# A change to a kernel

A Trainium2 kernel in raw Bass. Each change is traced through the code before it is run; then its result is given, and at the end why.

## The inputs

From the reference program:

~~~python
D_MODEL = 1024
BATCH = 1
SEQ = 512
DEPTH = 1
CHUNK = 64
BAND_PREV = 8
BAND = (BAND_PREV + 1) * CHUNK
REL_CLIP = 256
N_REL = REL_CLIP + CHUNK
W_A = D_MODEL // 2
HEAD_A = 64
H_A = W_A // HEAD_A
W_B = D_MODEL // 2
HEAD_B = 64
H_B = W_B // HEAD_B
DECAY_LORA = 64
A_LORA = 64
GATE_LORA = 128
D_FF = 4 * D_MODEL
ATT_COLS = 3 * W_A
RWKV_COLS = 3 * W_B + DECAY_LORA + A_LORA + GATE_LORA
GATE_COLS = 2 * D_MODEL
IN_COLS = ATT_COLS + RWKV_COLS + GATE_COLS
RMS_EPS = 1e-6
GN_EPS = HEAD_B * 1e-5
NEG_INF = -1e30
DEPTH_2 = 2
N_EVEN = (DEPTH_2 + 1) // 2
N_ODD = DEPTH_2 // 2
MIX_WIDTH = D_MODEL
HALF = MIX_WIDTH // 2
ML_HEADS = 4
ML_HD = HALF // ML_HEADS
ML_CHUNK = 64
FOX_HEADS = 8
FOX_HD = HALF // FOX_HEADS
FOX_QBLOCK = 128
SSM_HEADDIM = 64
SSM_HEADS = HALF // SSM_HEADDIM
SSM_GROUPS = 2
SSM_HPG = SSM_HEADS // SSM_GROUPS
SSM_STATE = 128
SSM_CONV = 4
SSM_CHUNK = 128
SSM_CONV_CH = HALF + 2 * SSM_GROUPS * SSM_STATE
POOL_WINDOWS = (2, 4, 8, 16)
FFN_CONV = 3
def setup_inputs(seed=0):
    out = dict(first_inputs(seed))
    for name, value in second_inputs(seed + 1).items():
        if name != "x":
            out[name + "_2"] = value
    return out
def setup_inputs(seed=0):
    import zlib
    import numpy as np
    out = dict(_drawn_inputs(seed))
    spreads = {}
    factors = {'ev_ml_norm_2': 8.0,
     'od_conv_b_2': 8.0,
     'od_d_skip_2': 8.0,
     'od_ssm_norm_2': 8.0,
     'od_pool_b_2': 8.0,
     'od_pool_scale_2': 2.824,
     'ffn_conv_b_2': 6.562}
    for name, (base, spread) in spreads.items():
        noise = np.random.default_rng([zlib.crc32(name.encode()), seed]).standard_normal(out[name].shape)
        drawn = base * np.exp(spread * noise) if base else spread * noise
        out[name] = __import__('jax').numpy.asarray(drawn.astype(out[name].dtype))
    for name, factor in factors.items():
        out[name] = (out[name] * factor).astype(out[name].dtype)
    return out
~~~

## The kernel

This version passes the check below. Parts that the changes do not touch are left out, as marked.

~~~python
from contextlib import ExitStack
import numpy as np
import concourse.bass as bass
from concourse import mybir
F32 = mybir.dt.float32
F32R = mybir.dt.float32r
BF16 = mybir.dt.bfloat16
I32 = mybir.dt.int32
ALU = mybir.AluOpType
ACT = mybir.ActivationFunctionType
AX_X = mybir.AxisListType.X
P = 128
T = 512
# ... lines 14 to 18 left out
HEADS = 8
HD = 64
# ... lines 21 to 23 left out
DIAG_PAD = 704
# ... lines 25 to 53 left out
VECTORS = [("pre_mix_g", 8), ("gate_bias", 16), ("shift_mu", 14), ("w0", 4), ("a0", 4), ("k_k", 4),
# ... lines 55 to 60 left out
CONSTANTS = [("ident", 128), ("same_head", 128), ("levels", HD * (LEVELS - 2)),
# ... lines 62 to 69 left out
    at, out = 0, {}
# ... lines 71 to 76 left out
        self.sem, self.base = sem, 0
    def at(self, n):
        return self.base + n
# ... lines 80 to 83 left out
        self.sem, self.n = sem, 0
# ... lines 85 to 88 left out
    def link(self, eng, ins):
        eng.wait_ge(self.sem, self.mark(ins))
UNIT_HALF = UNIT // 2
UNIT_HALVES = [slice(i * UNIT_HALF * P, (i + 1) * UNIT_HALF * P) for i in range(2)]
class Weights:
# ... lines 94 to 105 left out
    def free(self, ins, signal=None, n=0):
# ... lines 107 to 115 left out
    def load(self, sp, upto=None):
# ... lines 117 to 132 left out
    def round_half(self, act, scalar):
# ... lines 134 to 138 left out
        part = UNIT_HALVES[n]
# ... lines 140 to 162 left out
def network(nc, x_t, vectors, constants, rel_rev, stream, bias_line, bias_rows, gate_rows, out_t):
    n_units = stream.shape[0]
    ctx = ExitStack()
    with ctx:
        def sb(name, shape, dt=F32):
            return ctx.enter_context(nc.sbuf_tensor(name, shape, dt))
        def sem(name):
            return ctx.enter_context(nc.semaphore(name))
# ... lines 171 to 201 left out
        ps = ctx.enter_context(nc.psum_tensor("ps", [P, 8, T], F32))
# ... lines 203 to 205 left out
        def c(name, i=0, n=None, rows=P):
            a, m = con_cols[name]
            return con[0:rows, a + i:a + i + (m if n is None else n)]
        ident = c("ident")
        eps_of = {RMS_EPS: c("eps", 0, 1), LN_EPS: c("eps", 1, 1), GN_EPS: c("eps", 2, 1)}
        one = ones[:, 0:1]
        dve_chain = Chain(sem("dve_chain"))
# ... lines 213 to 241 left out
        zero_out = Signal(sem("zero_out"))
        zero_out2 = Signal(sem("zero_out2"))
# ... lines 244 to 254 left out
        V, S, TE, G = nc.vector, nc.scalar, nc.tensor, nc.gpsimd
        def bank(b, a=0, n=T, rows=slice(0, P)):
            return ps[rows, b, a:a + n]
        def tok(k, c0, n=P):
            return slice(c0 * P, c0 * P + n)
        def half(hh):
            return slice(HD * (hh % 2), HD * (hh % 2) + HD)
# ... lines 262 to 309 left out
        def product(pe, n_tiles, n_k, rhs, read, before=None, beside=None, prior=None, late=None):
# ... lines 311 to 403 left out
        def in_pairs(dve, first, second, alone=None, n=KD):
# ... lines 405 to 568 left out
        def ssm_norm():
# ... lines 570 to 576 left out
            def act(a):
# ... lines 578 to 581 left out
                for t in range(4):
                    a.wait_ge(norm_dve.sem, norm_dve.at(t + 3))
                    S.activation(ssm_split[:, 0, t, :], w[:, YS + t, :], ACT.Copy).then_inc(norm_high.sem, 1)
# ... lines 585 to 613 left out
        def split_rows(dve, rows, n, tile, j, rest, rounded, done=None):
            left, part = w[0:n, rest, :], w[0:n, rounded, 0:256].bitcast(BF16)
# ... lines 616 to 651 left out
        def stage_qkv():
# ... lines 653 to 658 left out
            def _(pe):
                def unit_blocks(m, k):
                    return (wts.split[:, m, h, k * P:(k + 1) * P] for h in range(2))
# ... lines 662 to 672 left out
                def part(m, first):
# ... lines 674 to 727 left out
            def _(act):
# ... lines 729 to 751 left out
                for m in range(AT_FIRST, N):
                    wts.round_high(act, S, m + SPLIT)
                    t = m - AT_FIRST
                    if t < KD:
                        act.wait_ge(norm_dve.sem, norm_dve.at(t + 3))
                        S.activation(xs[:, 0, t, :], w[:, SPARE[t % 2], :], ACT.Copy).then_inc(norm_high.sem, 1)
            @block.vector
            def _(dve):
# ... lines 760 to 774 left out
                V.tensor_copy(line[:, 0:REL_CLIP],
                              w[0:HEADS, 0, 0:1].to_broadcast([HEADS, REL_CLIP])).then_inc(dve_out.sem, 1)
# ... lines 777 to 820 left out
        def stage_band():
# ... lines 822 to 965 left out
            def _(act):
# ... lines 967 to 973 left out
                def copy(p):
                    if p >= 2:
                        act.wait_ge(pe_out2.sem, pe_out2.at(p - 1))
                    for hh in range(2):
                        act.wait_ge(pe_out.sem, pe_out.at(2 * p + hh + 1))
                        S.activation(pt[p % 2][hh][:, 0:width(p)], bank(TURN + hh, 0, width(p)),
                                     ACT.Copy).then_inc(act_out2.sem, 1)
# ... lines 981 to 1013 left out
        R, K, VV, CW, CG = 0, 8, 12, 16, 17
        AA, KK, GG, EE, AT, BO = 26, 30, 34, 38, 42, 46
        LW, CM = (18, 19, 22, 23), (20, 21, 24, 25)
        def stage_rwkv_in():
# ... lines 1018 to 1055 left out
            def keys(act, t):
                act.wait_ge(dve_out.sem, dve_out.at(t + 3))
                S.activation(w[:, KK + t, :], w[:, K + t, :], ACT.Identity, scale=v("k_k", t))
                S.activation(w[:, AT + t, :], w[:, K + t, :], ACT.Square, scale=v("k_k", t)).then_inc(act_out.sem, 1)
# ... lines 1060 to 1070 left out
            def exps(act, t):
# ... lines 1072 to 1080 left out
                S.activation(col[:, 32 + 4 * t:36 + 4 * t], cm[:, P - 1::P], ACT.Copy).then_inc(side_act.sem, 1)
# ... lines 1082 to 1191 left out
            act_out2.close(4)
            side_pe.close(PE_SPREAD)
# ... lines 1194 to 1200 stand in the diff
        def stage_rwkv_chunks():
            z = w[:, ZS, :]
# ... lines 1203 to 1211 stand in the diff
                return 3 if first else 3 - pe_token(g, ch)
# ... lines 1213 to 1219 stand in the diff
                eng.wait_ge(sig[g].sem, sig[g].at(ch * per + n))
            def wait_pe(eng, g, ch, n):
                wait(eng, pe_s, g, ch, n, PE_YZ)
            def wait_dve(eng, g, ch, n):
# ... lines 1224 to 1231 stand in the diff
                return w[rows, UT[g], 256 + i * HD:256 + (i + 1) * HD]
            def xx(g, i, rows):
                return w[rows, XX[g], i * HD:(i + 1) * HD]
            def four(ap):
                return ap.rearrange("p (a t) -> p a t", a=4)
            def wide(m, rows=P):
                return m.unsqueeze(1).to_broadcast([rows, 4, HD])
            def cols(ch):
# ... lines 1240 to 1251 stand in the diff
            GATE_BANK = 3
            FIRST_ROW = len(EARLY_GATES)
            HALF_K = KD // 2
            STAGED_IN = (0, 1, 1, 0)
# ... lines 1256 to 1269 stand in the diff
                        TE.matmul(out, high, xs[:, 0, k, :], start=(k == k0), stop=False)
                        yield
# ... lines 1272 to 1278 left out
                def token_major(g, ch):
                    if ch:
                        wait_act(pe, g, ch - 1, ACT_Y)
                    for j, src in enumerate((KK, K, VV)):
# ... lines 1283 to 1285 left out
                        for a in range(2):
                            ins = TE.transpose(bank(4 * g + j // 2, (j % 2) * 256 + a * P, P),
                                               w[:, src + 2 * g + a, cols(ch)], ident)
# ... lines 1289 to 1324 stand in the diff
                                moved_block(i, r)
                        for r in (UPPER, LOWER):
                            ins = turned_block(g, i, r)
                    ins.then_inc(pe_s[g].sem, 1)
# ... lines 1329 to 1335 stand in the diff
                    wait_act(pe, g, ch, ACT_T if l == 1 else act_level(l - 1))
                    if l == 1:
                        wait_dve(pe, g, ch, DVE_M)
                def level_x(l, g, ch):
                    ready_x(l, g, ch)
# ... lines 1341 to 1352 stand in the diff
                    wait_dve(pe, g, ch, dve_level(l, "x"))
                    for i in range(4):
                        for r in (UPPER, LOWER):
                            ins_t = t_block(l, g, i, r)
                        if i == 0:
                            ready_x(l_x, h, ch)
                        for r in (UPPER, LOWER):
                            ins_x = x_block(h, i, r)
                    ins_t.then_inc(pe_s[g].sem, 1)
                    ins_x.then_inc(pe_s[h].sem, 1)
                def level_u(l, g, ch):
                    wait_dve(pe, g, ch, dve_level(l, "x"))
                    for i in range(4):
# ... lines 1366 to 1432 stand in the diff
                        pe.wait_ge(ready_out.sem, ready_out.at(1))
                        pe.wait_ge(dve_out.sem, dve_out.at(-1))
# ... lines 1435 to 1443 left out
                    for g in range(2):
                        turn(g, ch)
                        for _ in range(AFTER_TURNS[g]):
# ... lines 1447 to 1499 stand in the diff
                    V.tensor_tensor(state(g), state(g), before, ALU.mult)
# ... lines 1501 to 1548 stand in the diff
                            add_u(l - 1)(1, ch)
# ... lines 1550 to 1567 stand in the diff
                    n = ap.shape[-1]
                    return S.activation(ap, ones[:, 0:n], ACT.Copy, scale=0.0)
                def token_major(g, ch):
                    wait_pe(act, g, ch, pe_token(g, ch))
                    S.activation(w[:, BK[g], :], bank(4 * g), ACT.Copy)
                    S.activation(w[:, VTOK, g * 256:(g + 1) * 256], bank(4 * g + 1, 0, 256),
                                 ACT.Copy).then_inc(act_s[g].sem, 1)
                def inverse(g, ch):
# ... lines 1576 to 1606 stand in the diff
                        act.wait_ge(norm_pool.sem, norm_pool.at(1))
                    elif ch == 3:
                        act.wait_ge(*row_done(FIRST_ROW))
                    act.wait_ge(tile_ready.sem, tile_ready.at(ch + 1))
# ... lines 1611 to 1634 stand in the diff
            def _(pool):
                def sum_halves(j):
                    pool.wait_ge(read_act.sem, read_act.at(2 * j + 2))
# ... lines 1638 to 1645 stand in the diff
                    sum_halves(j)
# ... lines 1647 to 1653 stand in the diff
                                 ).then_inc(row_done(FIRST_ROW + j)[0], 16)
# ... lines 1655 to 1657 left out
            zero_out.close(1)
            ready_out.close(2)
            side_pe.close(NT)
            zero_out2.close(1)
# ... lines 1662 to 1665 left out
        def stage_merge():
# ... lines 1667 to 1679 left out
            def part(a):
# ... lines 1681 to 1742 left out
            def _(act):
                def high_in(t):
                    S.activation(mix_split[:, 0, t, :], w[:, t, :], ACT.Copy).then_inc(norm_high.sem, 1)
# ... lines 1746 to 1835 left out
        def stage_linear(n_k, src, mode, out=None, sums=None, before=None, prior=tile_read, scaled=False,
# ... lines 1837 to 1871 left out
            def _(act):
# ... lines 1873 to 1875 left out
                for m in range(KD):
                    wts.round_high(act, S, (block0 + (m + 1) * n_k) // UNIT + SPLIT)
                    if m == 0 and scaled:
                        act.wait_ge(dve_out2.sem, dve_out2.at(1))
                        act.wait_ge(tile_read.sem, tile_read.at(1))
                        S.activation(first_high[:, 0, :], xt(0), ACT.Copy).then_inc(side_act.sem, 1)
# ... lines 1882 to 1945 left out
        def stage_relu2_up(before=None, prior=None):
# ... lines 1947 to 1970 left out
            def _(act):
# ... lines 1972 to 1978 left out
                for m in range(n_tiles):
# ... lines 1980 to 1986 left out
                    S.activation(hidden1[:, 0, m, :], w[:, SQ + m % 2, :], ACT.Copy).then_inc(high_out.sem, 1)
# ... lines 1988 to 2019 left out
        ROWS = 28
        ML_PARTS, FORGET_PARTS = ROWS + 4, ROWS + 5
# ... lines 2022 to 2025 left out
        def stage_even_in():
# ... lines 2027 to 2031 left out
            rows = ((0, 4, "ev_bi"), (4, 4, "ev_bf"), (8, 8, "ev_bff"))
            def row(i, n=8):
# ... lines 2034 to 2056 left out
            def gates_dve(dve, m):
# ... lines 2058 to 2061 left out
                elif m == 4:
# ... lines 2063 to 2065 left out
                    for j, n in ((1, 4), (2, 8)):
                        dve_chain.link(dve, V.tensor_scalar(row(j + 3, n), row(j, n), -1.0, None, ALU.mult))
                        V.tensor_tensor(row(j + 3, n), row(j, n), row(j + 3, n), ALU.max).then_inc(side_dve.sem, 1)
# ... lines 2069 to 2075 left out
                if m == 6:
                    V.tensor_tensor(row(0, 4), row(0, 4), row(1, 4), ALU.subtract).then_inc(side_dve.sem, 1)
# ... lines 2078 to 2080 left out
                elif m in (9, 13):
                    n, first, tile = {9: (8, ROWS + 3, FORGET_PARTS), 13: (4, ROWS, ML_PARTS)}[m]
# ... lines 2083 to 2139 left out
        def stage_even_mix():
# ... lines 2141 to 2157 left out
            def ml_steps(n):
                first = pair_steps(n_pairs - 1)
# ... lines 2160 to 2174 left out
            def own(i):
# ... lines 2176 to 2585 left out
        def stage_conv_ffn_up(layer):
# ... lines 2587 to 2617 left out
            def _(dve):
# ... lines 2619 to 2625 left out
                def join(j):
                    act_gate = w[:, y0 + 4 + j % 2, :]
                    value = w[:, y0 + 2 * j % 4, :]
                    dve.wait_ge(act_out2.sem, act_out2.at(j + 1))
                    dve_chain.link(dve, V.tensor_tensor(act_gate, act_gate, w[:, y0 + (2 * j + 1) % 4, :], ALU.mult))
                    V.tensor_tensor(value, act_gate, value, ALU.mult).then_inc(dve_out.sem, 1)
                    dve.wait_ge(high_out.sem, high_out.at(j + 1))
                    V.tensor_tensor(hidden2[:, 1, j, :], value, hidden2[:, 0, j, :].bitcast(F32),
                                    ALU.subtract).then_inc(low_out.sem, 1)
# ... lines 2635 to 2658 left out
        def stage_odd_in():
# ... lines 2660 to 2707 left out
            def dt_act(act, m):
# ... lines 2709 to 2713 left out
                elif m == 13:
                    act.wait_ge(side_dve.sem, side_dve.at(3))
                    S.activation(col[:, 64:104], bank(5, 32, 40), ACT.Exp).then_inc(falls_out.sem, 1)
                    for n, width in enumerate((T, 2 * P)):
                        act.wait_ge(keys_turned.sem, keys_turned.at(n + 1))
                        S.activation(w[:, BTOK + n, 0:width], bank(6 + n, 0, width), ACT.Copy).then_inc(keys_kept.sem, 1)
            def dt_dve(dve, m):
# ... lines 2721 to 2731 left out
                elif m == 9:
# ... lines 2733 to 2738 left out
                    V.tensor_tensor(drops.rearrange("p (a h) -> p a h", a=2),
                                    c("ident", 0, 8, rows=8).unsqueeze(1).to_broadcast([8, 2, 8]),
                                    drop.unsqueeze(2).to_broadcast([8, 2, 8]), ALU.mult).then_inc(side_dve.sem, 1)
# ... lines 2742 to 2789 left out
            def _(act):
# ... lines 2791 to 2807 left out
                for n, m in enumerate(ODD_ORDER):
# ... lines 2809 to 2811 left out
                    if m >= 12:
                        if n >= 2:
                            act.wait_ge(tile_read.sem, tile_read.at(n - 1))
                        S.activation(padded[0][:, 16:16 + T], bank(n % 4), ACT.Copy).then_inc(act_out.sem, 1)
# ... lines 2816 to 2880 left out
        def stage_ssd():
# ... lines 2882 to 2990 left out
            def _(act):
# ... lines 2992 to 3001 left out
                def high(t):
                    S.activation(pool_split[:, 0, t, :], w[:, PO + t, :], ACT.Copy).then_inc(norm_high.sem, 1)
# ... lines 3004 to 3010 left out
                S.activation(w[:, STATES[0], :], bank(STATE_BANKS[0]), ACT.Copy).then_inc(first_out.sem, 1)
# ... lines 3012 to 3133 left out
def blocks(m):
    k, n = m.shape
    return m.reshape(k // P, P, n // P, P).transpose(2, 0, 1, 3).reshape(-1, P, P)
def weight_stream(a):
# ... lines 3138 to 3146 left out
    up, down, half = a["w_up"][0], a["w_down"][0], FF1 // 2 * P
# ... lines 3148 to 3161 left out
def vector_array(a):
    cols, n = columns(VECTORS)
    out = np.zeros((P, n), np.float32)
    def put(name, m, rows=P):
        at, k = cols[name]
        out[0:rows, at:at + k] = m
# ... lines 3168 to 3199 left out
def constant_array():
    cols, n = columns(CONSTANTS)
    out = np.zeros((P, n), np.float32)
    i = np.arange(P)
    row, colm = i[:, None], i[None, :]
    def put(name, m):
        at, k = cols[name]
        out[:, at:at + k] = m
    put("ident", row == colm)
    put("same_head", row // HD == colm // HD)
    levels = []
    for l in range(LEVELS):
        s = 1 << l
        levels.append((row // (2 * s) == colm // (2 * s)) & (row % (2 * s) >= s) & (colm % (2 * s) < s))
# ... lines 3214 to 3220 stand in the diff
    put("inv_count", np.concatenate([1.0 / np.minimum(t + 1, win) for win in WINDOWS])[None])
    put("eps", np.array([[RMS_EPS, LN_EPS, GN_EPS]]))
    return out
def kernel(**inputs):
    import concourse.bacc as bacc
    from concourse.bass_utils import run_bass_kernel_spmd
    a = {k: np.asarray(m) for k, m in inputs.items()}
# ... lines 3228 to 3238 left out
    rows = nc.dram_tensor("bias_rows", (HEADS, P * (DIAG_PAD + 1)), F32, kind="Internal").ap()
# ... lines 3240 to 3244 left out
~~~

## The check

Each version is built for the chip and then run in the instruction-level simulator with its race detector on. The run must end, and the outputs must be finite and agree with the reference within bounds. A version can fail by a data race, a semaphore race, a deadlock, NaN or inf, wrong values, a read of memory that it has not written, or a refusal by the build. The simulator fills memory that was never written with NaN and refuses most reads of bytes that still belong to an earlier tile.

## Change 1, to the kernel above

~~~diff
--- before.py
+++ after.py
@@ -1194,7 +1194,7 @@
             side_act.close(ACT_EXP + 3)
             side_dve.close(4)
         N4 = (LW[0], LW[2])
-        UT, UF, XX, BK = (EE, EE + 3), (EE + 1, AA + 3), (EE + 2, AA + 2), (AA, AA + 1)
+        UT, XX, BK = (EE, EE + 3), (EE + 2, AA + 2), (AA, AA + 1)
         VTOK = CG
         ZS = CW
         LAST = LEVELS - 1
@@ -1203,9 +1203,10 @@
             pe_s = (pe_out, pe_out2)
             dve_s = (dve_out, dve_out2)
             act_s = (act_out, act_out2)
-            PE_TURN, PE_JOIN, PE_CROSS, PE_G, PE_SA, PE_YZ = 4, 20, 21, 22, 23, 24
-            DVE_U, DVE_M, DVE_JOIN, DVE_CROSS, DVE_Z = 1, 2, 13, 14, 15
-            ACT_TOK, ACT_T, ACT_UD, ACT_G, ACT_SA, ACT_I, ACT_Y = 1, 2, 8, 9, 10, 11, 12
+            TOP = LAST - 1
+            PE_TURN, PE_V, PE_G, PE_SA, PE_Z, PE_Y, PE_YZ = 4, 18, (20, 24), (21, 25), 22, 23, 26
+            DVE_U, DVE_M_ODD, DVE_M, DVE_ZA, DVE_Z = 1, 2, 3, 14, 15
+            ACT_TOK, ACT_T, ACT_G, ACT_SA, ACT_I, ACT_Y = 1, 2, (7, 9), (8, 10), 11, 12
             def pe_token(g, ch):
                 return 2 if (g, ch) == (0, 0) else 1
             def pe_pair(g, ch, first):
@@ -1213,7 +1214,7 @@
             def pe_level(l, part):
                 return 5 + 3 * (l - 1) + "xtu".index(part)
             def dve_level(l, part):
-                return 3 + 2 * (l - 1) + "xu".index(part)
+                return 4 + 2 * (l - 1) + "xu".index(part)
             def act_level(l):
                 return ACT_T + l
             def wait(eng, sig, g, ch, n, per):
@@ -1224,8 +1225,10 @@
                 wait(eng, dve_s, g, ch, n, DVE_Z)
             def wait_act(eng, g, ch, n):
                 wait(eng, act_s, g, ch, n, ACT_Y)
-            def n4(g, i, j, rows=slice(0, P), a=0, n=P):
-                return w[rows, N4[g] + i, j * P + a:j * P + a + n]
+            TO_R, TO_AT = 0, 1
+            def n4(g, i, left, right, r):
+                a = (i // 2) * 256 + (2 * left + right) * HD
+                return w[r, N4[g] + i % 2, a:a + HD]
             def tt(g, i, rows):
                 return w[rows, UT[g], i * HD:(i + 1) * HD]
             def uu(g, i, rows):
@@ -1240,12 +1243,10 @@
                 return slice(ch * P, (ch + 1) * P)
             def state(g):
                 return z[:, 2 * g * HD:2 * (g + 1) * HD].rearrange("p (a d) -> p a d", d=HD)
-            def uf(g, r, a):
-                return w[r, UF[g], :].rearrange("p (a t) -> p a t", a=4)[:, :, a:a + HD]
             UPPER, LOWER = half(0), half(1)
             UNITY = slice(256, 512)
-            MOVED_BANK = BONUS_BANK = 7
-            JOIN_OUT = (LOWER, UPPER)
+            MOVED_BANK, BONUS_BANK = 4, 7
+            HALVES = (UPPER, LOWER)
             def home(g, r):
                 return r if g == 0 else (LOWER if r == UPPER else UPPER)
             u0 = wts.block // UNIT
@@ -1256,14 +1257,13 @@
             AFTER_TURNS = (8, 4)
             def row_done(n):
                 return spilled[n % 4], 16 * (n // 4 + 1)
-            def twice(ap):
-                return ap.unsqueeze(1).to_broadcast([ap.shape[0], 2, HD])
-            def twice_out(r, b, a):
-                return ps[r, b, a:a + 2 * HD].rearrange("p (a d) -> p a d", a=2)
+            def by_bank(ap):
+                return ap.rearrange("p (a b t) -> p b a t", a=2, b=2)
             @block.tensor
             def _(pe):
                 def half_gate(ch):
                     out, k0 = bank(GATE_BANK), HALF_K * (ch % 2)
+                    wait_dve(pe, 0, ch, DVE_M_ODD)
                     for k in range(k0, k0 + HALF_K):
                         last = k == k0 + HALF_K - 1
                         high, low = wts.take(pe)
@@ -1289,36 +1289,40 @@
                     ins.then_inc(pe_s[g].sem, 1)
                 def pairs(first):
                     def step(g, ch):
-                        if first == 2:
-                            wait_act(pe, g, ch, ACT_TOK)
-                        elif ch:
+                        if ch and not first:
                             wait_act(pe, g, ch - 1, ACT_Y)
                             wait_dve(pe, g, ch - 1, DVE_Z)
-                        for j, (left, right) in enumerate(((KK, AT), (KK, R), (K, AT), (K, R))):
-                            for i in (first, first + 1):
-                                t, r = 2 * g + i // 2, half(i)
-                                ins = TE.matmul(bank(4 * g + (i + 2) % 4, j * P, P), w[r, left + t, cols(ch)],
-                                                w[r, right + t, cols(ch)], start=True, stop=True)
+                        for j, left in enumerate((KK, K)):
+                            for h, r in enumerate(HALVES):
+                                for i in (first, first + 1):
+                                    t, own = 2 * g + i // 2, half(i)
+                                    ins = TE.matmul(
+                                        ps[r, 4 * g + 2 + i % 2, (i // 2) * 256 + j * P:(i // 2) * 256 + (j + 1) * P
+                                           ].rearrange("p (a t) -> p a t", a=2),
+                                        w[own, left + t, ch * P + h * HD:ch * P + (h + 1) * HD],
+                                        w[own, R + t:AT + t + 1:AT - R, ch * P + h * HD:ch * P + (h + 1) * HD],
+                                        start=True, stop=True)
                         ins.then_inc(pe_s[g].sem, 1)
                     return step
                 def turned_block(g, i, r):
-                    return TE.matmul(ps[r, 4 * g + 2, i * HD:(i + 1) * HD], uu(g, i, r), c("ident64")[r, :],
+                    return TE.matmul(ps[r, 4 * g + 1, i * HD:(i + 1) * HD], uu(g, i, r), c("ident64")[r, :],
                                      start=(i == 0), stop=False, skip_group_check=True)
                 def moved_block(i, r):
                     TE.matmul(ps[home(1, r), MOVED_BANK, i * HD:(i + 1) * HD], c("ident64")[r, :], uu(1, i, r),
                               start=True, stop=True)
                 def x_block(g, i, r):
-                    return TE.matmul(ps[home(g, r), 4 * g + 1, i * HD:(i + 1) * HD], n4(g, i, 0, r, r.start, HD),
+                    return TE.matmul(ps[home(g, r), 4 * g, i * HD:(i + 1) * HD], n4(g, i, 0, TO_AT, r),
                                      tt(g, i, r), start=True, stop=True)
                 def t_block(l, g, i, r):
                     o = home(g, r)
-                    return TE.matmul(ps[r, 4 * g + 2, i * HD:(i + 1) * HD], uu(g, i, o), xx(g, i, o), start=False,
-                                     stop=(l == LAST - 1), skip_group_check=True)
+                    return TE.matmul(ps[r, 4 * g + 1, i * HD:(i + 1) * HD], uu(g, i, o), xx(g, i, o), start=False,
+                                     stop=(l == TOP - 1), skip_group_check=True)
                 def u_block(g, i, o):
-                    return TE.matmul(ps[o, 4 * g, i * HD:(i + 1) * HD], xx(g, i, o), uu(g, i, o), start=True,
+                    return TE.matmul(ps[o, 4 * g + 2, i * HD:(i + 1) * HD], xx(g, i, o), uu(g, i, o), start=True,
                                      stop=True)
                 def turn(g, ch):
                     wait_dve(pe, g, ch, DVE_U)
+                    wait_act(pe, g, ch, ACT_TOK)
                     for i in range(4):
                         if g == 1:
                             for r in (UPPER, LOWER):
@@ -1329,7 +1333,7 @@
                 def bonus(ch):
                     if ch == 0:
                         pe.wait_ge(dve_out3.sem, dve_out3.at(0))
-                    wait_act(pe, 1, ch, ACT_T)
+                    wait_dve(pe, 1, ch, DVE_M_ODD)
                     TE.matmul(bank(BONUS_BANK), c("same_head"), w[:, BO + ch, :], start=True, stop=True
                               ).then_inc(side_pe.sem, 1)
                 def ready_x(l, g, ch):
@@ -1341,12 +1345,6 @@
                     for i in range(4):
                         for r in (UPPER, LOWER):
                             ins = x_block(g, i, r)
-                    ins.then_inc(pe_s[g].sem, 1)
-                def level_t(l, g, ch):
-                    wait_dve(pe, g, ch, dve_level(l, "x"))
-                    for i in range(4):
-                        for r in (UPPER, LOWER):
-                            ins = t_block(l, g, i, r)
                     ins.then_inc(pe_s[g].sem, 1)
                 def level_t_x(l, g, l_x, ch):
                     h = 1 - g
@@ -1366,67 +1364,69 @@
                         for o in (UPPER, LOWER):
                             ins = u_block(g, i, o)
                     ins.then_inc(pe_s[g].sem, 1)
-                def join(g, ch):
-                    wait_act(pe, g, ch, act_level(LAST - 1))
-                    for i in range(4):
-                        ins = TE.matmul(twice_out(JOIN_OUT[g], 4 * g + 1, i * HD), n4(g, i, 0, UPPER, HD, HD),
-                                        twice(tt(g, i, UPPER)), start=True, stop=True)
-                    ins.then_inc(pe_s[g].sem, 1)
-                def cross(g, ch):
-                    wait_dve(pe, g, ch, DVE_JOIN)
-                    for i in range(4):
-                        ins = TE.matmul(twice_out(UPPER, 4 * g + 2, i * HD), xx(g, i, JOIN_OUT[g]),
-                                        twice(uu(g, i, JOIN_OUT[g])), start=True, stop=True)
-                    ins.then_inc(pe_s[g].sem, 1)
-                def values_of(g, i):
-                    return w[:, VTOK, g * 256 + i * HD:g * 256 + (i + 1) * HD]
+                def values_of(g, i, r):
+                    return w[r, VTOK, g * 256 + i * HD:g * 256 + (i + 1) * HD]
+                def keys_of(g, i, r):
+                    return w[r, BK[g], i * HD:(i + 1) * HD], w[r, BK[g], 256 + i * HD:256 + (i + 1) * HD]
+                def taken_of(g, i, r):
+                    return w[r, XX[g], 256 + i * HD:256 + (i + 1) * HD]
                 def state_of(g, i):
                     t, r = 2 * g + i // 2, half(i)
                     return t, r, z[r, t * HD:(t + 1) * HD]
-                def right_out(g, i):
-                    return twice_out(slice(0, P), 4 * g + (3, 0)[i % 2], (i // 2) * P)
-                def right_state(g, ch):
-                    wait_dve(pe, g, ch, dve_level(LAST - 1, "u"))
+                def right_out(g, i, h):
+                    return ps[home(g, HALVES[h]), 4 * g + i % 2, (i // 2) * HD:(i // 2 + 1) * HD]
+                def right_values(g, ch):
+                    wait_dve(pe, g, ch, dve_level(TOP, "x"))
                     for i in range(4):
-                        t, r, zt = state_of(g, i)
-                        TE.matmul(right_out(g, i), w[r, AT + t, cols(ch)], twice(zt), start=(i < 2), stop=False,
-                                  skip_group_check=True)
-                def right_values(g):
+                        for h, r in enumerate(HALVES):
+                            ins = TE.matmul(right_out(g, i, h), n4(g, i, 1, TO_AT, r), values_of(g, i, r),
+                                            start=(i < 2), stop=False, skip_group_check=True)
+                    ins.then_inc(pe_s[g].sem, 1)
+                def right_state(g, h, ch):
+                    wait_pe(pe, g, ch, PE_V)
+                    if h:
+                        wait_dve(pe, g, ch, DVE_ZA)
                     for i in range(4):
-                        ins = TE.matmul(right_out(g, i), n4(g, i, 2), twice(values_of(g, i)), start=False, stop=True,
-                                        skip_group_check=True)
+                        t, own, zt = state_of(g, i)
+                        ins = TE.matmul(right_out(g, i, h), w[own, AT + t, ch * P + h * HD:ch * P + (h + 1) * HD], zt,
+                                        start=False, stop=True, skip_group_check=True)
                     ins.then_inc(pe_s[g].sem, 1)
-                def solve(g, ch):
-                    wait_act(pe, g, ch, ACT_G)
-                    wait_dve(pe, g, ch, DVE_CROSS)
+                def solve(g, h, ch):
+                    if not h:
+                        wait_dve(pe, g, ch, dve_level(TOP, "u"))
+                    wait_act(pe, g, ch, ACT_G[h])
+                    r = HALVES[h]
+                    o = home(g, r)
                     for i in range(4):
-                        ins = TE.matmul(twice_out(slice(0, P), 4 * g + 2, i * HD), w[:, UF[g], i * P:(i + 1) * P],
-                                        twice(w[:, XX[g], i * HD:(i + 1) * HD]), start=True, stop=True)
+                        ins = TE.matmul(ps[r, 4 * g + 3, i * HD:(i + 1) * HD], uu(g, i, o), xx(g, i, o), start=True,
+                                        stop=True)
                     ins.then_inc(pe_s[g].sem, 1)
-                def output_at(g, i):
-                    return bank(4 * g + 1, (i // 2) * P, P, half(i))
-                def output_state(g, ch):
-                    wait_dve(pe, g, ch, DVE_JOIN)
+                def output_at(g, i, h):
+                    return bank(4 * g + 2, (i // 2) * P + h * HD, HD, half(i))
+                def output_state(g, h, ch):
                     for i in range(4):
-                        t, r, zt = state_of(g, i)
-                        TE.matmul(output_at(g, i), zt, w[r, R + t, cols(ch)], start=(i < 2), stop=False,
-                                  skip_group_check=True)
-                def output(g, ch):
-                    wait_act(pe, g, ch, ACT_SA)
-                    taken = [w[:, XX[g], 256 + i * HD:256 + (i + 1) * HD] for i in range(4)]
+                        t, own, zt = state_of(g, i)
+                        TE.matmul(output_at(g, i, h), zt, w[own, R + t, ch * P + h * HD:ch * P + (h + 1) * HD],
+                                  start=(h == 0 and i < 2), stop=False, skip_group_check=True)
+                def output(g, h, ch):
+                    wait_act(pe, g, ch, ACT_SA[h])
+                    r = HALVES[h]
                     for i in range(4):
-                        TE.matmul(output_at(g, i), taken[i], n4(g, i, 1), start=False, stop=False,
+                        TE.matmul(output_at(g, i, h), taken_of(g, i, r), n4(g, i, 0, TO_R, r), start=False, stop=False,
                                   skip_group_check=True)
                     for i in range(4):
-                        TE.matmul(output_at(g, i), values_of(g, i), n4(g, i, 3), start=False, stop=True,
-                                  skip_group_check=True)
-                    for first in (0, 2):
-                        zz = {i: bank(4 * g + 3, (i // 2) * HD, HD, half(i)) for i in (first, first + 1)}
-                        for i, out in zz.items():
-                            TE.matmul(out, w[:, BK[g], i * HD:(i + 1) * HD], taken[i], start=True, stop=False)
-                        for i, out in zz.items():
-                            ins = TE.matmul(out, w[:, BK[g], 256 + i * HD:256 + (i + 1) * HD], values_of(g, i),
-                                            start=False, stop=True)
+                        ins = TE.matmul(output_at(g, i, h), values_of(g, i, r), n4(g, i, 1, TO_R, r), start=False,
+                                        stop=True, skip_group_check=True)
+                    if not h:
+                        ins.then_inc(pe_s[g].sem, 1)
+                def next_state(g, h, ch):
+                    wait_act(pe, g, ch, ACT_SA[h])
+                    r = HALVES[h]
+                    for i in range(4):
+                        out = bank(4 * g + 3, 256 + (i // 2) * HD, HD, half(i))
+                        to_taken, to_values = keys_of(g, i, r)
+                        TE.matmul(out, to_taken, taken_of(g, i, r), start=True, stop=False)
+                        ins = TE.matmul(out, to_values, values_of(g, i, r), start=False, stop=True)
                     ins.then_inc(pe_s[g].sem, 1)
                 for ch in range(NT):
                     if ch == 0:
@@ -1447,53 +1447,48 @@
                             next(dense)
                     level_x(1, 0, ch)
                     bonus(ch)
-                    for l in range(1, LAST):
+                    for l in range(1, TOP):
                         level_t_x(l, 0, l, ch)
                         level_u(l, 0, ch)
-                        if l < LAST - 1:
+                        if l < TOP - 1:
                             level_t_x(l, 1, l + 1, ch)
                             level_u(l, 1, ch)
-                    level_t(LAST - 1, 1, ch)
-                    join(0, ch)
-                    level_u(LAST - 1, 1, ch)
-                    join(1, ch)
+                    level_t_x(TOP - 1, 1, TOP, ch)
+                    level_u(TOP - 1, 1, ch)
+                    level_x(TOP, 1, ch)
+                    for g in range(2):
+                        right_values(g, ch)
+                        level_u(TOP, g, ch)
+                        right_state(g, 0, ch)
                     pe.wait_ge(read_act.sem, read_act.at(ch + 1))
                     for g in range(2):
-                        right_state(g, ch)
+                        solve(g, 0, ch)
+                        output_state(g, 0, ch)
                     for g in range(2):
-                        output_state(g, ch)
-                        cross(g, ch)
+                        next_state(g, 0, ch)
+                        output(g, 0, ch)
                     for g in range(2):
-                        right_values(g)
+                        right_state(g, 1, ch)
+                        wait_pe(pe, g, ch, PE_Y)
+                        output_state(g, 1, ch)
                     for g in range(2):
-                        solve(g, ch)
+                        solve(g, 1, ch)
                     for g in range(2):
-                        output(g, ch)
+                        output(g, 1, ch)
+                        next_state(g, 1, ch)
             @block.vector
             def _(dve):
-                def masked(first):
-                    def step(g, ch):
-                        wait_pe(dve, g, ch, pe_pair(g, ch, first))
-                        for i in (first, first + 1):
-                            ins = V.copy_predicated(w[:, N4[g] + i, :], c("mask4").bitcast(I32),
-                                                    bank(4 * g + (i + 2) % 4))
-                        if first:
-                            ins.then_inc(dve_s[g].sem, 1)
-                    return step
-                def unit_blocks(first):
-                    def step(g, ch):
-                        wait_pe(dve, g, ch, pe_pair(g, ch, first))
-                        if ch and not first:
-                            wait_act(dve, g, ch - 1, ACT_I)
-                        b = 4 * g + (first + 2) % 4
-                        for r in (UPPER, LOWER):
-                            ins = V.copy_predicated(four(w[r, UT[g], UNITY])[:, first:first + 2, :],
-                                                    c("level0_t")[r, :].bitcast(I32).unsqueeze(1).to_broadcast(
-                                                        [HD, 2, HD]),
-                                                    ps[r, b:b + 2, r.start:r.start + HD])
-                        if first:
-                            ins.then_inc(dve_s[g].sem, 1)
-                    return step
+                def masked(g, b, ch):
+                    V.copy_predicated(w[:, N4[g] + b, :], c("mask4").bitcast(I32),
+                                      bank(4 * g + 2 + b)).then_inc(dve_s[g].sem, 1)
+                def unit_blocks(g, ch):
+                    wait_pe(dve, g, ch, pe_pair(g, ch, 2))
+                    if ch:
+                        wait_act(dve, g, ch - 1, ACT_I)
+                    blocks = ps[:, 4 * g + 2:4 * g + 4, :].rearrange("p b (a j) -> p b a j", a=2)
+                    V.copy_predicated(by_bank(w[:, UT[g], UNITY]),
+                                      c("level0_t").bitcast(I32).unsqueeze(1).unsqueeze(1).to_broadcast([P, 2, 2, HD]),
+                                      blocks[:, :, :, HD:2 * HD]).then_inc(dve_s[g].sem, 1)
                 def decay_state(g, ch):
                     at = 16 + 8 * g + ch
                     before = col[:, at:at + 5:4].unsqueeze(2).to_broadcast([P, 2, HD])
@@ -1501,48 +1496,40 @@
                 def mask_x(l):
                     def step(g, ch):
                         wait_pe(dve, g, ch, pe_level(l, "x"))
-                        V.tensor_tensor(four(w[:, XX[g], 0:256]), four(bank(4 * g + 1, 0, 256)),
+                        V.tensor_tensor(four(w[:, XX[g], 0:256]), four(bank(4 * g, 0, 256)),
                                         wide(c("levels", (l - 1) * HD, HD)), ALU.mult).then_inc(dve_s[g].sem, 1)
                     return step
                 def add_u(l):
                     def step(g, ch):
                         wait_pe(dve, g, ch, pe_level(l, "u"))
-                        V.tensor_tensor(w[:, UT[g], UNITY], w[:, UT[g], UNITY], bank(4 * g, 0, 256),
+                        V.tensor_tensor(w[:, UT[g], UNITY], w[:, UT[g], UNITY], bank(4 * g + 2, 0, 256),
                                         ALU.add).then_inc(dve_s[g].sem, 1)
                     return step
                 def add_bonus(ch):
                     dve.wait_ge(side_pe.sem, side_pe.at(ch + 1))
                     V.tensor_tensor(w[:, BO + ch, :], bank(BONUS_BANK), w[:, VV + ch, :], ALU.mult)
-                def join(g, ch):
-                    wait_pe(dve, g, ch, PE_JOIN)
-                    o = JOIN_OUT[g]
-                    V.tensor_copy(w[o, XX[g], 0:256], ps[o, 4 * g + 1, 0:256]).then_inc(dve_s[g].sem, 1)
-                def cross(g, ch):
-                    wait_pe(dve, g, ch, PE_CROSS)
-                    V.tensor_copy(uf(g, UPPER, HD), four(ps[UPPER, 4 * g + 2, 0:256])).then_inc(dve_s[g].sem, 1)
-                def next_state(g, ch):
+                def add_state(g, h, ch):
                     zt = state(g)
+                    new = bank(4 * g + 3, 256, P).rearrange("p (a d) -> p a d", d=HD)
+                    if not h:
+                        wait_pe(dve, g, ch, PE_Z)
+                        V.tensor_tensor(zt, zt, new, ALU.add).then_inc(dve_s[g].sem, 1)
+                        return
                     at = 32 + 8 * g + ch
                     after = col[:, at:at + 5:4].unsqueeze(2).to_broadcast([P, 2, HD])
                     wait_pe(dve, g, ch, PE_YZ)
-                    dve_chain.link(dve, V.tensor_tensor(
-                        zt, zt, bank(4 * g + 3, 0, P).rearrange("p (a d) -> p a d", d=HD), ALU.add))
+                    dve_chain.link(dve, V.tensor_tensor(zt, zt, new, ALU.add))
                     V.tensor_tensor(zt, zt, after, ALU.mult).then_inc(dve_s[g].sem, 1)
                 for g in range(2):
                     dve_chain.link(dve, V.tensor_copy(four(w[:, UT[g], UNITY]), wide(c("ident64"))))
                 for ch in range(NT):
-                    if ch == 0:
-                        dve.wait_ge(zero_out.sem, zero_out.at(1))
-                    unit_blocks(0)(0, ch)
-                    masked(0)(0, ch)
-                    unit_blocks(2)(0, ch)
-                    if ch == 0:
-                        dve.wait_ge(zero_out2.sem, zero_out2.at(1))
-                    masked(0)(1, ch)
-                    unit_blocks(0)(1, ch)
-                    unit_blocks(2)(1, ch)
-                    masked(2)(0, ch)
-                    masked(2)(1, ch)
+                    for g in range(2):
+                        unit_blocks(g, ch)
+                        if ch == 0:
+                            zero = (zero_out, zero_out2)[g]
+                            dve.wait_ge(zero.sem, zero.at(1))
+                        for b in (1, 0):
+                            masked(g, b, ch)
                     for l in range(1, LAST):
                         mask_x(l)(0, ch)
                         if l > 1:
@@ -1550,18 +1537,16 @@
                         mask_x(l)(1, ch)
                         if l == 2:
                             add_bonus(ch)
-                        if l > LAST - 3:
-                            g = l - (LAST - 2)
+                        if TOP - 3 < l < TOP:
+                            g = l - (TOP - 2)
                             if ch:
                                 wait_dve(dve, g, ch - 1, DVE_Z)
                             decay_state(g, ch)
                         add_u(l)(0, ch)
-                    join(0, ch)
-                    add_u(LAST - 1)(1, ch)
-                    join(1, ch)
-                    for step in (cross, next_state):
+                    add_u(TOP)(1, ch)
+                    for h in range(2):
                         for g in range(2):
-                            step(g, ch)
+                            add_state(g, h, ch)
             @block.scalar
             def _(act):
                 def zero(ap):
@@ -1576,31 +1561,25 @@
                     wait_pe(act, g, ch, PE_TURN)
                     if g == 1:
                         S.activation(w[:, UT[g], UNITY], bank(MOVED_BANK, 0, 256), ACT.Copy)
-                    S.activation(w[:, UT[g], 0:256], bank(4 * g + 2, 0, 256), ACT.Copy).then_inc(act_s[g].sem, 1)
+                    S.activation(w[:, UT[g], 0:256], bank(4 * g + 1, 0, 256), ACT.Copy).then_inc(act_s[g].sem, 1)
                 def level_t(l, g, ch):
                     wait_pe(act, g, ch, pe_level(l, "t"))
-                    S.activation(w[:, UT[g], 0:256], bank(4 * g + 2, 0, 256), ACT.Copy).then_inc(act_s[g].sem, 1)
-                def diagonal(g, ch):
-                    wait_dve(act, g, ch, dve_level(LAST - 1, "u"))
-                    for r in (UPPER, LOWER):
-                        ins = S.activation(uf(g, r, r.start), four(w[home(g, r), UT[g], UNITY]), ACT.Copy)
-                    ins.then_inc(act_s[g].sem, 1)
-                def right_side(g, ch):
-                    wait_pe(act, g, ch, PE_G)
-                    out = w[:, XX[g], 0:256].rearrange("p (a b d) -> p a b d", a=2, b=2)
-                    for b in range(2):
-                        ins = S.activation(out[:, :, b, :], bank(4 * g + (3, 0)[b], 0, 2 * P).rearrange(
-                            "p (a d) -> p a d", d=P)[:, :, 0:HD], ACT.Copy)
-                    ins.then_inc(act_s[g].sem, 1)
-                def taken_up(g, ch):
-                    wait_pe(act, g, ch, PE_SA)
-                    S.activation(w[:, XX[g], 256:512], bank(4 * g + 2, 0, 256), ACT.Copy).then_inc(act_s[g].sem, 1)
+                    S.activation(w[:, UT[g], 0:256], bank(4 * g + 1, 0, 256), ACT.Copy).then_inc(act_s[g].sem, 1)
+                def right_side(g, h, ch):
+                    wait_pe(act, g, ch, PE_G[h])
+                    o = home(g, HALVES[h])
+                    S.activation(by_bank(w[o, XX[g], 0:256]), ps[o, 4 * g:4 * g + 2, 0:P].rearrange(
+                        "p b (a d) -> p b a d", a=2), ACT.Copy).then_inc(act_s[g].sem, 1)
+                def taken_up(g, h, ch):
+                    wait_pe(act, g, ch, PE_SA[h])
+                    r = HALVES[h]
+                    S.activation(w[r, XX[g], 256:512], ps[r, 4 * g + 3, 0:256], ACT.Copy).then_inc(act_s[g].sem, 1)
                 def unity(g, ch):
                     S.activation(four(w[:, UT[g], UNITY]), wide(c("ident64")), ACT.Copy).then_inc(act_s[g].sem, 1)
                 def output(g, ch):
                     wait_pe(act, g, ch, PE_YZ)
                     S.activation(w[:, YB + 2 * g:YB + 2 * g + 2, cols(ch)],
-                                 bank(4 * g + 1, 0, 256).rearrange("p (a t) -> p a t", a=2),
+                                 bank(4 * g + 2, 0, 256).rearrange("p (a t) -> p a t", a=2),
                                  ACT.Copy).then_inc(act_s[g].sem, 1)
                 def stage_half(ch):
                     if ch == 2:
@@ -1611,24 +1590,25 @@
                     S.activation(staged[:, STAGED_IN[ch], :], bank(GATE_BANK), ACT.Copy).then_inc(read_act.sem, 1)
                 act.wait_ge(ready_out.sem, ready_out.at(1))
                 zero(z[:, 0:256])
-                for i in range(4):
-                    ins = zero(w[:, N4[0] + i, :])
+                for b in range(2):
+                    ins = zero(w[:, N4[0] + b, :])
                 ins.then_inc(zero_out.sem, 1)
                 for ch in range(NT):
                     token_major(0, ch)
                     token_major(1, ch)
-                    if ch == 0:
-                        for g in range(2):
-                            zero(w[:, UF[g], :])
                     for g in range(2):
                         inverse(g, ch)
                     stage_half(ch)
-                    for l in range(1, LAST):
+                    for l in range(1, TOP):
                         for g in range(2):
                             level_t(l, g, ch)
                         if ch < 2 and l < 3:
                             wts.round_half(act, S)
-                    for step in (diagonal, right_side, taken_up, unity, output):
+                    for h in range(2):
+                        for step in (right_side, taken_up):
+                            for g in range(2):
+                                step(g, h, ch)
+                    for step in (unity, output):
                         for g in range(2):
                             step(g, ch)
             @block.gpsimd
@@ -1638,8 +1618,8 @@
                     G.tensor_tensor(staged[:, j, :], staged[:, 0, :], staged[:, 1, :], ALU.add
                                     ).then_inc(norm_pool.sem, 1)
                 pool.wait_ge(ready_out.sem, ready_out.at(2))
-                for i in range(4):
-                    ins = G.memset(w[:, N4[1] + i, :], 0.0)
+                for b in range(2):
+                    ins = G.memset(w[:, N4[1] + b, :], 0.0)
                 ins.then_inc(zero_out2.sem, 1)
                 for j in range(2):
                     wts.subtract_low(pool, G, u0 + j + SPLIT)
@@ -1647,7 +1627,7 @@
             @block.sync
             def _(sp):
                 for j in range(2):
-                    wait_dve(sp, 1, j, DVE_JOIN)
+                    wait_dve(sp, 1, j, dve_level(TOP, "u"))
                     wts.load(sp, u0 + j + SPLIT + RING)
                     sp.wait_ge(norm_pool.sem, norm_pool.at(j + 1))
                     sp.dma_start(gate_rows[FIRST_ROW + j], staged[:, j, :]
@@ -3214,7 +3194,7 @@
     put("levels", np.concatenate([np.tile(m[:HD, :HD], (2, 1)) for m in levels[1:LEVELS - 1]], axis=1))
     put("level0_t", np.tile(levels[0][:HD, :HD].T, (2, 1)))
     put("ident64", row % HD == np.arange(HD)[None])
-    put("mask4", np.concatenate([row < colm, row <= colm, row < colm, row <= colm], axis=1))
+    put("mask4", np.tile(np.concatenate([row % HD <= colm[:, :HD], row % HD < colm[:, :HD]], axis=1), (1, 4)))
     put("diag_qk", np.where(colm > row, NEG, 0.0))
     put("diag_st", np.where(colm < row, NEG, 0.0))
     t = np.arange(16)
~~~

### Trace

1. Hunks, in order.
   - UF is dropped. TOP = LAST-1. The PE, DVE and ACT count constants are renumbered.
   - `n4` uses two tiles per group. MOVED_BANK goes from 7 to 4. `HALVES` and `by_bank` are new.
   - `half_gate` waits DVE_M_ODD. `pairs` writes 64-token blocks into banks 4g+2 and 4g+3. The turn/T bank becomes 4g+1, x becomes 4g, u becomes 4g+2.
   - join and cross go. right_state, solve, output_state, output and next_state run per half h.
   - DVE: `unit_blocks`, `masked` and `add_state` change, and decay moves one level earlier.
   - ACT: `right_side` and `taken_up` run per half, and fewer tiles are zeroed. Pool zeroes two tiles, SP waits on `dve_level(TOP, "u")` in place of `DVE_JOIN`, and `mask4` changes.

2. PE counts. The old PE_JOIN = 20 after five levels gives LAST = 6, so TOP = 5. Token and pairs give 1..3, turn gives 4, levels 1..4 give 5..16, and x of level 5 gives 17. right_values is 18 = PE_V. level_u(5) is 19 = pe_level(5,"u"). right_state is 20, solve 21, next_state(0) 22 = PE_Z, output(0) 23 = PE_Y, right_state(1) 24, solve(1) 25. output(1) does not increment and next_state(1) gives 26 = PE_YZ. All agree.

3. DVE and ACT counts. DVE: unit_blocks 1, masked b=1 2, masked b=0 3, levels 4..13, add_state 14 and 15. ACT: token 1, inverse 2, level_t 3..6, right_side/taken_up 7, 8, 9, 10, unity 11, output 12. In `level_x` the diff leaves one `ins.then_inc` in place. The x/t/u order for g=0 is x1 t1 u1 up to x5; g=1 gets x5 from the explicit `level_x(TOP, 1, ch)`. The counts close.

4. Is the pairs operand right? R=0 and AT=42, so `R + t:AT + t + 1:AT - R` picks tiles t and t+42, shape [64,2,64]. The output view is [64,2,64], 128 columns at (i//2)*256 + j*128. For i=3, j=1 that is columns 384..511 of bank 4g+3, inside the bank. `n4` reads (i//2)*256+(2*left+right)*64 in tile i%2, which matches. `mask4` is 128 columns tiled four times, 512 in all, with `<=` for R and `<` for AT. Both are right.

5. unit_blocks takes columns 64..127 of each 256 block, KK against AT, with head i = 2a+b through `by_bank`. Shapes are [128,2,2,64] on all three operands. The identity it overlays comes from the linked tensor_copy at ch=0, later from `unity`, guarded by ACT_I.

6. Are zeros missing? copy_predicated fills N4[g]+0 and +1, tiles 18, 19 and 22, 23. ACT zeroes the first pair and Pool the second. DVE waits zero_out and zero_out2 before `masked`. No printed reader remains for UF.

7. Bank 3 as gate bank. Pairs write it for odd i. masked b=1 reads it and gives count 2; `half_gate` waits that before its first matmul. AFTER_TURNS 8+4 matches twelve yields if each of four k gives three, but some of those lines are left out. solve writes bank 3 only after read_act reaches ch+1. Bonus in bank 7 waits DVE_M_ODD of g=1, and add_bonus reads it at l=2, before the level-5 u that solve(1,0) waits for.

8. Bank 4 for the moved block: `turn` now waits ACT_TOK, after which both token banks are read. x_block in bank 4 waits ACT_T, after inverse has read it. T accumulates in bank 4g+1 and nothing starts a group there until right_out. right_out waits x5, which waited act_level(4), so the last T is read.

9. `has_written`. right_values starts on i=0 and i=1 for both halves, in disjoint quadrants. i=2, 3 find clear bits and overwrite. right_state accumulates, and no start touches banks 4g or 4g+1 in between. output_state starts at h=0, i<2 only; columns of h=1 find clear bits. next_state's starts in bank 4g+3 hit only finished results. Values are sound.

10. State z. Decay for g=0 at l=3 and g=1 at l=4 precedes mask_x(5)(g), which right_values waited for. add_state(0) waits PE_Z, issued after output_state(g,0), and matmuls complete in program order. right_state(g,1) waits DVE_ZA. add_state(1) waits PE_YZ, after every read. XX[o,0:256] is overwritten after count 20, later than level_u(5) at 19.

11. Row tiles. The Trainium skill's PSUM page says TensorE writes from different row tiles into one bank and quadrant at once collide, and software must synchronise them. right_values contracts over rows r, right_state over rows `own`. For i=1, h=0 these are 0..63 and 64..127, into the same part of bank 4g+1. `wait_pe(pe, g, ch, PE_V)` orders them. right_state stays apart by parity: even i in bank 4g, odd i in 4g+1.

12. The same question for bank 4g+3. solve(1,0) contracts rows 64..127 into UPPER; next_state(1,0) contracts 0..63 into UPPER. ACT_SA[0] means solve was read, so it was complete. next_state(0) to solve(1) passes through DVE_ZA. Ordered.

13. The same question for bank 4g+2. output_state(g,0), i=1 and 3: `w[own, R + t, ...]` and zt on rows 64..127, output on half(i) = rows 64..127. output(g,0), i=1 and 3: `taken_of(g, i, r)` on rows 0..63, output on rows 64..127 at the same columns, start=False. These are different row tiles, same bank and quadrants. Which wait lies between?
   - PE order is solve(0,0), output_state(0,0), solve(1,0), output_state(1,0), next_state(0,0), output(0,0).
   - `wait_act(pe, g, ch, ACT_SA[h])` follows taken_up(g,0), which waited PE_SA[0] = 21, set by solve(g,0), issued before output_state(g,0).
   - ACT's earlier right_side(1,0) saw only right_state(1,0), earlier still.
   - output_state has no increment. So no wait covers its completion before output(g,0), for either group.

14. Does the other half share that gap? At h=1 output_state(g,1) is issued before solve(g,1), so ACT_SA[1] covers it. From output(g,0) to output_state(g,1) `wait_pe(pe, g, ch, PE_Y)` stands. Only the first half lacks an order.

15. Can in-order issue close it? The TensorE page says matmuls start and end in program order, but also that different row tiles run concurrently, and the PSUM rule asks for synchronisation. The intervening next_state matmuls use rows 0..63 and need not wait for rows 64..127. Time probably separates them in practice, since solve's ACT round trip is long against four small matmuls. A detector that follows semaphores would still see two unordered writes to bank 2.

16. Deadlock: ACT enters right_side(0,0) after level_t(4) and stage_half; PE reaches count 20 without needing it. DVE's add_state(0) needs PE_Z, which needs ACT_SA[0]. No cycle. SP's wait of 13 on g=1 is reached. The close lines for the main signals are left out.

17. Weighing: values, counts and space look sound. The one open place is output_state(g,0) followed by output(g,0) in bank 4g+2, rows 64..127, from two row tiles with no wait. The forecast is a PSUM race reported there at ch=0, g=0; doubt remains over whether the detector treats row tiles as unordered at that distance.

Verdict before the run: it fails with a data race (chance of passing: 46 in 100).

### Result

The version failed with a data race.

~~~text
PsumBankConflict: PSUM bank conflict (core 0): PE WRITE(ps) and the earlier PE WRITE(ps) both use PSUM bank 2, partitions 64-95, and nothing orders them: the earlier instruction is PE instruction #1515 and engine PE is only synchronized with PE instructions through #1511. PSUM collision: two Tensor Engine matmuls from different row tiles (stationary operands at SBUF partitions 64 and 0, tiling mode 64x64) write the same PSUM bank quadrant (partitions 64-127 and 64-127) without ordering. The PE array runs different row tiles of one tiling mode concurrently; on trn2 this is NRT error 1004 (PSUM_COLLISION) at 4 or more fp32 columns per matmul and silently wrong sums at 1-2 columns.
Prior Instruction I-3002 :  PE Matmult out=[dt.float32@ps_set+263296:[[4096, 64], [1, 64]]] in=[dt.float32@work_set+1638912:[[25600, 64], [1, 64]], dt.float32@work_set+1646656:[[25600, 64], [1, 64]]] start_tensor_calc=False stop_tensor_calc=False tile_size=(64, 64) tile_position=(64, 64) 
Current Instruction I-3024 :  PE Matmult out=[dt.float32@ps_set+263168:[[4096, 64], [1, 64]]] in=[dt.float32@work_set+9728:[[25600, 64], [1, 64]], dt.float32@work_set+20800:[[25600, 64], [1, 64]]] start_tensor_calc=False stop_tensor_calc=False tile_size=(64, 64) tile_position=(0, 64) 
~~~

## Trying a fix

Step 13 found this fault. Instruction #1515 is `output_state(0, 0, ch)`, i=3, from rows 64; the current one is `output(0, 0, ch)`, i=1, from rows 0, in bank 2. PE is known complete only through #1511, the last matmul of `solve(0, 0, ch)`. A repair must put output_state before the increment that `ACT_SA[0]` rests on, as step 14's half does, and carry along the wait that freed the bank.

~~~diff
--- before.py
+++ after.py
@@ -1393,6 +1393,4 @@
                     ins.then_inc(pe_s[g].sem, 1)
                 def solve(g, h, ch):
-                    if not h:
-                        wait_dve(pe, g, ch, dve_level(TOP, "u"))
                     wait_act(pe, g, ch, ACT_G[h])
                     r = HALVES[h]
@@ -1405,4 +1403,6 @@
                     return bank(4 * g + 2, (i // 2) * P + h * HD, HD, half(i))
                 def output_state(g, h, ch):
+                    if not h:
+                        wait_dve(pe, g, ch, dve_level(TOP, "u"))
                     for i in range(4):
                         t, own, zt = state_of(g, i)
@@ -1463,6 +1463,6 @@
                     pe.wait_ge(read_act.sem, read_act.at(ch + 1))
                     for g in range(2):
+                        output_state(g, 0, ch)
                         solve(g, 0, ch)
-                        output_state(g, 0, ch)
                     for g in range(2):
                         next_state(g, 0, ch)
~~~

The increment of `solve(g, 0, ch)` now follows output_state on PE, so `taken_up` and the wait for `ACT_SA[0]` order output(g, 0) after it, for both groups. The moved wait still keeps output_state off bank 4g+2 until `add_u(TOP)` has read it, and still precedes solve. No count or space changes and no new cycle appears. What remains is a second fault hidden behind this one, perhaps in left-out lines; a pass is the likelier end. Chance of passing: 85 in 100.

The patched version passed the check.

The pass confirms that a new issue order with the wait carried along orders the pair; the patched version was not run on a chip. The patch cures the fault and gives up only issuing each group's first `solve` ahead of its `output_state`. "A repair must put output_state before the increment" is too strong: an increment of its own, waited on before `output`, would also order them. The hunks were not tested singly.

## Why change 1 failed

The deciding rule is in the message and on the Trainium skill's PSUM page: different row tiles must not write one bank and quadrant at the same time.

Before the change, `output_state` was issued ahead of `solve`, and `output` waited `ACT_SA`, so the increment of `solve` covered the state term.

A chip would be harmed if the two writes overlapped. Whether they would overlap is not known, since no run on a chip is shown.

The trace in hindsight. Step 13 decided it: it named the operands, the bank, the rows and the missing increment, and found that the `ACT_SA[0]` chain reaches only `solve`.

The result settles the doubt of steps 15 and 17: the detector does count row tiles as unordered at that distance. Step 15's "Time probably separates them in practice" is a guess that no run shows. Step 7's twelve yields rest on left-out lines. Step 14's reason for the second half, `output_state` issued before `solve`, is the very order that the patched version gives the first half. Its pass supports the remaining closures only as far as the simulator goes.

To carry over. When two matmuls of one tiling mode whose operands start on different row tiles write one PSUM bank and quadrant, accumulating or not, follow the later one's wait back to the exact PE instruction that raised it, and check that the earlier write was issued at or before that instruction. A matmul group without its own increment is covered by a later matmul's increment that is waited on, or by an explicit drain.
